# A change to a kernel

A Trainium2 kernel in Tile. Each change is traced through the code before it is run; then its result is given, and at the end why.

## The inputs

From the reference program:

~~~python
D_MODEL = 1024
BATCH = 1
SEQ = 1024
DEPTH = 1
N_META = 16
GRID_W = 64
M_HEADS = 4
M_DV = 256
M_DK = 128
M_INNER = M_HEADS * M_DV
M_CONV = 3
M_CHUNK = 64
NA_HEADS = 8
NA_DH = 64
NA_INNER = NA_HEADS * NA_DH
NA_WIN_H_MAX = 8
NA_WIN_W = 16
NA_SEG_W = NA_WIN_W
NA_REGION_W = 2 * NA_WIN_W
N_BRANCH = 2
D_FF = 4 * D_MODEL
EPS = 1e-6
NEG_LOG_GATE = -1e9
OFF_MX = 0
OFF_MO = OFF_MX + M_INNER
OFF_MG = OFF_MO + M_INNER
OFF_Q = OFF_MG + 4 * M_HEADS
OFF_K = OFF_Q + NA_INNER
OFF_V = OFF_K + NA_INNER
OFF_G = OFF_V + NA_INNER
D_IN_PROJ = OFF_G + N_BRANCH * D_MODEL
kernel_name = "hybrid_mlstm_natten_block"
_first_inputs = setup_inputs
_narrow_inputs = setup_inputs
~~~

The reference program's inputs, by name, type and shape:

~~~text
x: float32 [1, 1024, 1024]
meta_tokens: float32 [16, 1024]
norm1_g: float32 [1024]
w_in: float32 [1024, 5648]
mlstm_conv_w: float32 [3, 1, 1024]
mlstm_conv_b: float32 [1024]
mlstm_wq: float32 [4, 256, 128]
mlstm_wk: float32 [4, 256, 128]
mlstm_gate_b: float32 [4, 4]
mlstm_norm_g: float32 [4, 256]
mlstm_skip: float32 [1024]
na_q_norm_g: float32 [64]
na_k_norm_g: float32 [64]
na_rpb: float32 [8, 15, 31]
na_meta_bias: float32 [8, 16]
w_branch_a: float32 [1024, 1024]
w_branch_b: float32 [512, 1024]
w_out: float32 [1024, 1024]
norm2_g: float32 [1024]
w_ff1: float32 [1024, 4096]
w_ff2: float32 [4096, 1024]
~~~

## The kernel

This version passes the check below.

~~~python
from collections import deque
from contextlib import ExitStack
import numpy as np
import concourse.bass as bass
import concourse.tile as tile
from concourse import mybir
F32 = mybir.dt.float32
F32R = mybir.dt.float32r
AF = mybir.ActivationFunctionType
OP = mybir.AluOpType
PSUM = bass.MemoryType.PSUM
DRAM = bass.MemoryType.DRAM
D = 1024
S = 1024
NM = 16
L = S + NM
KC = 8
EPS = 1e-6
BIG = 1e30
NB3 = ((0, 352), (352, 352), (704, 336))
NB2 = ((NM, 512), (NM + 512, 512))
REG0 = (0, 8, 24, 32)
NSLOT = 46
C_G1, C_G2, C_CW, C_CB, C_NG, C_SK, C_GQ, C_GK, C_GB, NCOL = 0, 8, 16, 40, 48, 56, 64, 65, 66, 67
K_ID, K_ON, K_MF, K_MB, K_CM, NCON = 0, 128, 256, 384, 512, 544
class Filler:
    def __init__(self):
        self.jobs = deque()
        self.done = set()
        self.debt = 0.0
    def add(self, name, gen):
        self.jobs.append((name, gen))
    def _step(self):
        name, gen = self.jobs[0]
        try:
            return next(gen)
        except StopIteration:
            self.jobs.popleft()
            self.done.add(name)
            return 0.0
    def fill(self, us):
        self.debt += us
        while self.debt > 0 and self.jobs:
            self.debt -= self._step()
        if not self.jobs:
            self.debt = 0.0
    def need(self, name):
        while name not in self.done:
            self._step()
        self.debt = min(self.debt, 0.0)
class Weights:
    def __init__(self, nc, slot, raw, ahead):
        self.nc, self.slot, self.raw, self.ahead = nc, slot, raw, ahead
        self.srcs = []
        self.raws = {}
        self.parts = {}
        self.n_dma = 0
        self.n_split = 0
    def add(self, src, n):
        self.srcs.append((src, n))
        return len(self.srcs) - 1
    def load_to(self, i):
        while self.n_dma <= min(i, len(self.srcs) - 1):
            src, n = self.srcs[self.n_dma]
            t = self.raw(f"wr{self.n_dma}")
            dst = t[:, 0:n * src.shape[-1]]
            if n > 1:
                dst = dst.rearrange("p (a b) -> p a b", a=n)
            self.nc.sync.dma_start(dst, src)
            self.raws[self.n_dma] = (t, n * src.shape[-1])
            self.n_dma += 1
    def split_to(self, i):
        while self.n_split <= min(i, len(self.srcs) - 1):
            j = self.n_split
            self.load_to(j + self.ahead)
            t, w = self.raws.pop(j)
            h = self.slot(f"wh{j}", F32R)
            l = self.slot(f"wl{j}", F32R)
            self.nc.scalar.copy(h[:, 0:w], t[:, 0:w])
            self.nc.gpsimd.tensor_sub(l[:, 0:w], t[:, 0:w], h[:, 0:w].bitcast(F32))
            self.parts[j] = (h, l)
            self.n_split += 1
    def get(self, i, ahead=1):
        self.split_to(i + ahead)
        return self.parts.pop(i)
def build(tc, A, taps=None):
    nc = tc.nc
    taps = taps or {}
    V, SC, GP, PE = nc.vector, nc.scalar, nc.gpsimd, nc.tensor
    dma = nc.sync.dma_start
    ctx = ExitStack()
    def tap(name, ap):
        if name in taps:
            dma(taps[name], ap)
    cp = ctx.enter_context(tc.tile_pool(name="const", bufs=1))
    sp = ctx.enter_context(tc.tile_pool(name="slots", bufs=NSLOT))
    psg = ctx.enter_context(tc.tile_pool(name="psg", bufs=2, space=PSUM))
    psx = ctx.enter_context(tc.tile_pool(name="psx", bufs=6, space=PSUM))
    dp = ctx.enter_context(tc.tile_pool(name="scratch", bufs=1, space=DRAM))
    qp = ctx.enter_context(tc.tile_pool(name="tiny", bufs=8))
    def slot(name, dt=F32):
        return sp.tile([128, L], dt, name=name, tag="S")
    def bank(name="x"):
        return psx.tile([128, 512], F32, name=name, tag="x")
    def gbank(name="g"):
        return psg.tile([128, 512], F32, name=name, tag="g")
    def tiny(n=1, name="tn"):
        return qp.tile([128, 8], F32, name=name, tag="tiny")[:, 0:n]
    def mm3(out, ah, al, bh, bl, first, last):
        PE.matmul(out, ah, bh, start=first, stop=False)
        PE.matmul(out, ah, bl, start=False, stop=False)
        PE.matmul(out, al, bh, start=False, stop=last)
    cols = cp.tile([128, NCOL], F32, name="cols")
    con = cp.tile([128, NCON], F32, name="con")
    xt = [slot(f"x{t}") for t in range(8)]
    xmeta = slot("xmeta")
    dma(xt[0][:, 0:D], A["x"][0:128, :])
    dma(con, A["con"])
    dma(cols, A["cols"])
    for t in range(1, 8):
        dma(xt[t][:, 0:D], A["x"][t * 128:(t + 1) * 128, :])
    dma(xmeta[0:NM, 0:D], A["meta"])
    ident = con[:, K_ID:K_ID + 128]
    ones_blk = con[:, K_ON:K_ON + 128]
    eps_t = cp.tile([128, 1], F32, name="eps")
    V.memset(eps_t, EPS)
    def col(i):
        return cols[:, i:i + 1]
    F = Filler()
    W = Weights(nc, slot, slot, 1)
    def wcol(src, c0, kc, width=128):
        return W.add(src[:, c0:c0 + width].rearrange("(k p) c -> p k c", p=128), kc)
    def wrow(src, r0):
        return W.add(src[r0:r0 + 128, :], 1)
    def rstd(out, ss, n, p=128):
        m = ss.shape[-1]
        v = tiny(m, "rv")[0:p]
        a = tiny(m, "ra")[0:p]
        r = tiny(m, "rr")[0:p]
        V.tensor_scalar(v, ss, 1.0 / n, EPS, OP.mult, OP.add)
        SC.activation(a, v, AF.Sqrt)
        V.reciprocal(r, a)
        V.tensor_tensor(a, r, r, OP.mult)
        V.tensor_tensor(a, a, v, OP.mult)
        V.tensor_scalar(a, a, -0.5, 1.5, OP.mult, OP.add)
        V.tensor_tensor(out, r, a, OP.mult)
    w_in = A["w_in"]
    OFF_MO, OFF_MG, OFF_Q, OFF_K, OFF_V, OFF_G = 1024, 2048, 2064, 2576, 3088, 3600
    w_mx, w_mo, w_q, w_k, w_v = {}, {}, {}, {}, {}
    for j in (0, 1):
        w_mx[j] = wcol(w_in, j * 128, KC)
    for u in range(4):
        for j in (2 * u, 2 * u + 1):
            w_mo[j] = wcol(w_in, OFF_MO + j * 128, KC)
        if u < 3:
            for j in (2 * u + 2, 2 * u + 3):
                w_mx[j] = wcol(w_in, j * 128, KC)
    for u in range(4):
        w_q[u] = wcol(w_in, OFF_Q + u * 128, KC)
        w_k[u] = wcol(w_in, OFF_K + u * 128, KC)
        w_v[u] = wcol(w_in, OFF_V + u * 128, KC)
    w_gb = [wcol(w_in, OFF_G + D + j * 128, KC) for j in range(8)]
    w_b = [wcol(A["w_b"], j * 128, 4) for j in range(8)]
    w_ga = [wcol(w_in, OFF_G + j * 128, KC) for j in range(8)]
    w_a = [wcol(A["w_a"], j * 128, KC) for j in range(8)]
    w_o = [wrow(A["w_out"], k * 128) for k in range(8)]
    w_1, w_2 = {}, {}
    for f in range(5):
        w_1[f] = wcol(A["w_ff1"], f * 128, KC)
        if f > 0:
            w_2[f - 1] = wrow(A["w_ff2"], (f - 1) * 128)
    for g in range(1, 8):
        for f in range(4 * g + 1, 4 * g + 5):
            if f < 32:
                w_1[f] = wcol(A["w_ff1"], f * 128, KC)
            w_2[f - 1] = wrow(A["w_ff2"], (f - 1) * 128)
    W.load_to(1)
    wg_raw = slot("wg_raw")
    dma(wg_raw[:, 0:128].rearrange("p (k c) -> p k c", k=KC),
        w_in[:, OFF_MG:OFF_MG + 16].rearrange("(k p) c -> p k c", p=128))
    xh = [slot(f"xh{k}", F32R) for k in range(KC)]
    xl = [slot(f"xl{k}", F32R) for k in range(KC)]
    ss = cp.tile([128, 16], F32, name="ss1")
    rs = cp.tile([128, 16], F32, name="rs1")
    junk = slot("junk")
    for t in range(8):
        SC.activation(junk[:, 0:D], xt[t][:, 0:D], AF.Square, accum_out=ss[:, t:t + 1])
        rstd(rs[:, t:t + 1], ss[:, t:t + 1], D)
        V.tensor_scalar(xt[t][:, 0:D], xt[t][:, 0:D], rs[:, t:t + 1], None, OP.mult)
        if t == 3:
            SC.activation(junk[0:NM, 0:D], xmeta[0:NM, 0:D], AF.Square, accum_out=ss[0:NM, 8:9])
            rstd(rs[0:NM, 8:9], ss[0:NM, 8:9], D, NM)
            V.tensor_scalar(xmeta[0:NM, 0:D], xmeta[0:NM, 0:D], rs[0:NM, 8:9], None, OP.mult)
            pm = bank("pm")
            for k in range(KC):
                PE.transpose(pm[:, k * NM:(k + 1) * NM], xmeta[0:NM, k * 128:(k + 1) * 128], ident[0:NM, 0:NM])
            for k in range(KC):
                SC.activation(xh[k][:, 0:NM], pm[:, k * NM:(k + 1) * NM], AF.Copy, scale=col(C_G1 + k))
                V.scalar_tensor_tensor(xl[k][:, 0:NM], pm[:, k * NM:(k + 1) * NM], col(C_G1 + k),
                                       xh[k][:, 0:NM].bitcast(F32), OP.mult, OP.subtract)
        if t % 4 == 3:
            n0 = NM + (t // 4) * 512
            for k in range(KC):
                pt = bank("pt")
                for i in range(4):
                    PE.transpose(pt[:, i * 128:(i + 1) * 128], xt[t - 3 + i][:, k * 128:(k + 1) * 128], ident)
                SC.activation(xh[k][:, n0:n0 + 512], pt, AF.Copy, scale=col(C_G1 + k))
                V.scalar_tensor_tensor(xl[k][:, n0:n0 + 512], pt, col(C_G1 + k),
                                       xh[k][:, n0:n0 + 512].bitcast(F32), OP.mult, OP.subtract)
    def gemm_in(wi, blocks, evac, ks=KC, act=(xh, xl), off=0):
        wh, wl = W.get(wi)
        for b, (n0, n) in enumerate(blocks):
            ps = gbank()
            for k in range(ks):
                c = slice(k * 128, (k + 1) * 128)
                mm3(ps[:, 0:n], wh[:, c], wl[:, c], act[0][k][:, n0 - off:n0 - off + n],
                    act[1][k][:, n0 - off:n0 - off + n], k == 0, k == ks - 1)
                yield 3 * n * 0.000422
            evac(b, n0, n, ps[:, 0:n])
    xm = {}
    def job_xm(j):
        xm[j] = slot(f"xm{j}")
        yield from gemm_in(w_mx[j], NB3, lambda b, n0, n, ps: SC.copy(xm[j][:, n0:n0 + n], ps))
    tmo = {}
    def job_mo(j):
        tmo[j] = slot(f"tmo{j}")
        yield from gemm_in(w_mo[j], NB2, lambda b, n0, n, ps: SC.activation(
            tmo[j][:, n0 - NM:n0 - NM + n], ps, AF.Tanh, scale=0.5))
    msp = ExitStack()
    mp = msp.enter_context(tc.tile_pool(name="m", bufs=2))
    gi = slot("gi")
    def job_gates():
        wgf = slot("wgf")
        V.memset(wgf[:, 0:1024], 0.0)
        gv = wgf[:, 0:1024].rearrange("p (k c) -> p k c", k=KC)
        rv = wg_raw[:, 0:128].rearrange("p (k c) -> p k c", k=KC)
        for src, dst in ((0, 0), (4, 64), (8, 32), (12, 96)):
            V.tensor_copy(gv[:, :, dst:dst + 4], rv[:, :, src:src + 4])
        gh, gl = slot("gh", F32R), slot("gl", F32R)
        SC.copy(gh[:, 0:1024], wgf[:, 0:1024])
        V.tensor_sub(gl[:, 0:1024], wgf[:, 0:1024], gh[:, 0:1024].bitcast(F32))
        for n0, n in NB3:
            ps = gbank()
            for k in range(KC):
                c = slice(k * 128, (k + 1) * 128)
                mm3(ps[:, 0:n], gh[:, c], gl[:, c], xh[k][:, n0:n0 + n], xl[k][:, n0:n0 + n], k == 0, k == KC - 1)
                yield 3 * n * 0.000422
            SC.activation(gi[:, n0:n0 + n], ps[:, 0:n], AF.Identity, bias=col(C_GB))
    F.add("gates", job_gates())
    for j in (0, 1):
        F.add(f"xm{j}", job_xm(j))
    for u in range(4):
        for j in (2 * u, 2 * u + 1):
            F.add(f"mo{j}", job_mo(j))
        if u < 3:
            for j in (2 * u + 2, 2 * u + 3):
                F.add(f"xm{j}", job_xm(j))
    F.need("gates")
    R = 36
    tm = cp.tile([128, 8, 2, 4, 4], F32, name="tm")
    kam = cp.tile([NM, 4], F32, name="kam")
    decb = cp.tile([128, 8, 8], F32, name="decb")
    rowd = dp.tile([8, S], F32, name="rowd")
    decd = dp.tile([8, 8], F32, name="decd")
    def gate_math():
        li, ff, e1, lf, d0, b, m = (slot(f"gt{i}") for i in range(7))
        rev = slice(L - 1, NM - 1, -1)
        V.tensor_copy(li[0:R, 0:L], gi[0:R, 0:L])
        V.tensor_copy(ff[0:R, 0:L], gi[64:64 + R, 0:L])
        V.memset(li[32:36, 0:NM], -1e9)
        V.tensor_copy(li[32:36, NM:L], gi[32:36, rev])
        V.tensor_copy(ff[32:36, NM:L], gi[96:100, rev])
        SC.activation(e1[0:R, :], ff[0:R, :], AF.Abs)
        SC.activation(e1[0:R, :], e1[0:R, :], AF.Exp, scale=-1.0)
        SC.activation(e1[0:R, :], e1[0:R, :], AF.Ln, bias=1.0)
        V.scalar_tensor_tensor(lf[0:R, :], ff[0:R, :], 0.0, e1[0:R, :], OP.min, OP.subtract)
        V.memset(lf[32:36, 0:NM], 0.0)
        GP.memset(d0[0:R, :], 1.0)
        GP.memset(d0[0:R, 0:1], 0.0)
        GP.memset(d0[0:R, NM:L].rearrange("p (c t) -> p c t", t=128)[:, :, 0:1], 0.0)
        yield
        V.tensor_tensor_scan(b[0:R, :], d0[0:R, :], lf[0:R, :], 0.0, OP.mult, OP.add)
        V.tensor_tensor_scan(m[0:R, :], lf[0:R, :], li[0:R, :], 0.0, OP.add, OP.max)
        yield
        ch = lambda t: t[0:R, NM:L].rearrange("p (c t) -> p c t", t=128)
        bend = ch(b)[:, :, 127:128]
        mnew = ch(m)[:, :, 127:128]
        mprev = m[0:R, NM - 1:L - 1].rearrange("p (c t) -> p c t", t=128)[:, :, 0:1]
        ra, w, ka, g = e1, ff, d0, lf
        V.tensor_sub(ra[0:R, :], b[0:R, :], m[0:R, :])
        V.tensor_tensor(ch(w), ch(ra), mprev.to_broadcast([R, 8, 128]), OP.add)
        SC.activation(ch(w), ch(w), AF.Exp)
        V.tensor_sub(li[0:R, :], li[0:R, :], b[0:R, :])
        dl = mp.tile([R, 8, 1], F32, name="dl", bufs=1)
        V.tensor_sub(dl, bend, mnew)
        V.tensor_tensor(ch(ka), ch(li), dl.to_broadcast([R, 8, 128]), OP.add)
        dm = mp.tile([R, 1], F32, name="dm", bufs=1)
        V.tensor_sub(dm, b[0:R, NM - 1:NM], m[0:R, NM - 1:NM])
        V.tensor_scalar(ka[0:R, 0:NM], li[0:R, 0:NM], dm, None, OP.add)
        SC.activation(ka[0:R, :], ka[0:R, :], AF.Exp)
        dc = mp.tile([R, 8, 1], F32, name="dc", bufs=1)
        V.tensor_add(dc, dl, mprev)
        SC.activation(dc, dc, AF.Exp)
        SC.activation(g[0:R, :], m[0:R, :], AF.Exp, scale=-1.0)
        yield
        t1, t2, rn = slot("t1"), slot("t2"), gi
        GP.memset(t1[:, 0:S], 0.0)
        GP.memset(t2[:, 0:S], 0.0)
        for dst, p, src in ((rn, 0, ra), (t1, 0, li), (t1, 64, ka), (t2, 0, w), (t2, 64, g)):
            V.tensor_copy(dst[p:p + 4, 0:S], src[0:4, NM:L])
            GP.tensor_copy(dst[p + 32:p + 36, 0:S], src[32:36, rev])
        dma(rowd[0:4, :], rn[0:4, 0:S])
        dma(rowd[4:8, :], rn[32:36, 0:S])
        dma(decd[0:4, :], dc[0:4].rearrange("p c o -> p (c o)"))
        dma(decd[4:8, :], dc[32:36].rearrange("p c o -> p (c o)"))
        dma(decb.rearrange("p a b -> p (a b)"),
            decd.rearrange("a b -> (a b)").rearrange("(o n) -> o n", o=1).to_broadcast([128, 64]))
        yield
        pk = bank("pk")
        PE.transpose(pk[0:NM, 0:R], ka[0:R, 0:NM], ident[0:R, 0:R])
        V.tensor_copy(kam, pk[0:NM, 0:4])
        for i, tt in enumerate((t1, t2)):
            for c4 in range(2):
                pt = bank("pt")
                for c in range(4):
                    PE.transpose(pt[:, c * 128:(c + 1) * 128], tt[:, (c4 * 4 + c) * 128:(c4 * 4 + c + 1) * 128], ident)
                V.tensor_copy(tm[:, c4 * 4:c4 * 4 + 4, i],
                              pt.rearrange("p (c g r) -> p c g r", c=4, g=4)[:, :, :, 0:4])
        yield
    gm = gate_math()
    ya = {}
    sx = {}
    def conv(u, e):
        j = 2 * u + e
        x_, c_ = xm[j], slot(f"xc{j}")
        SC.activation(c_, x_, AF.Identity, scale=col(C_CW + 8 + j), bias=col(C_CB + j))
        V.scalar_tensor_tensor(c_[:, 1:L], x_[:, 0:L - 1], col(C_CW + j), c_[:, 1:L], OP.mult, OP.add)
        V.scalar_tensor_tensor(c_[:, 0:L - 1], x_[:, 1:L], col(C_CW + 16 + j), c_[:, 0:L - 1], OP.mult, OP.add)
        t_ = slot(f"xt{j}")
        SC.activation(t_, c_, AF.Tanh, scale=0.5)
        V.scalar_tensor_tensor(c_, t_, 1.0, c_, OP.add, OP.mult)
        h_, l_ = slot(f"xch{j}", F32R), slot(f"xcl{j}", F32R)
        V.tensor_copy(h_, c_)
        V.tensor_sub(l_, c_, h_.bitcast(F32))
        sx[j] = c_
        return h_, l_
    def head(u):
        wr = mp.tile([128, 4, 128], F32, name="wqkr", tag="wqkr", bufs=1)
        dma(wr[:, 0:2], A["wq"][u].rearrange("(e p) d -> p e d", p=128))
        dma(wr[:, 2:4], A["wk"][u].rearrange("(e p) d -> p e d", p=128))
        wqk = slot(f"wqk{u}", F32R)
        wv = wqk[:, 0:1024].rearrange("p (l a d) -> p l a d", l=2, a=4)
        SC.copy(wv[:, 0], wr)
        GP.tensor_sub(wv[:, 1], wr, wv[:, 0].bitcast(F32))
        F.need(f"xm{2 * u + 1}")
        vh = [slot(f"vh{u}{i}", F32R) for i in range(2)]
        vl = [slot(f"vl{u}{i}", F32R) for i in range(2)]
        va = lambda t: t.rearrange("p (c e) -> p c e", c=4)
        vmh = mp.tile([NM, 260], F32R, name="vmh", tag="vmh", bufs=1)
        vml = mp.tile([NM, 260], F32R, name="vml", tag="vml", bufs=1)
        for i in range(2):
            GP.memset(va(vh[i])[:, :, 256:257].bitcast(F32), 1.0)
            GP.memset(va(vh[i])[:, :, 257:260].bitcast(F32), 0.0)
            GP.memset(va(vl[i])[:, :, 256:260].bitcast(F32), 0.0)
        GP.memset(vmh[:, 256:257].bitcast(F32), 1.0)
        GP.memset(vmh[:, 257:260].bitcast(F32), 0.0)
        GP.memset(vml[:, 256:260].bitcast(F32), 0.0)
        xc = [conv(u, 0)]
        F.fill(2)
        xc.append(conv(u, 1))
        F.fill(3)
        for c2 in range(4):
            pt = bank("pt")
            for c in range(2):
                for e in range(2):
                    c0 = NM + (c2 * 2 + c) * 128
                    PE.transpose(pt[:, (c * 2 + e) * 128:(c * 2 + e + 1) * 128], xm[2 * u + e][:, c0:c0 + 128], ident)
            dh = va(vh[c2 // 2])[:, (c2 % 2) * 2:(c2 % 2) * 2 + 2, 0:256]
            dl = va(vl[c2 // 2])[:, (c2 % 2) * 2:(c2 % 2) * 2 + 2, 0:256]
            pv = pt.rearrange("p (c e) -> p c e", c=2)
            SC.copy(dh, pv)
            V.tensor_sub(dl, pv, dh.bitcast(F32))
            F.fill(1)
        pt = bank("pt")
        for e in range(2):
            PE.transpose(pt[0:NM, e * 128:(e + 1) * 128], xm[2 * u + e][:, 0:NM], ident)
        SC.copy(vmh[:, 0:256], pt[0:NM, 0:256])
        V.tensor_sub(vml[:, 0:256], pt[0:NM, 0:256], vmh[:, 0:256].bitcast(F32))
        F.fill(4)
        qh, ql = slot(f"qh{u}", F32R), slot(f"ql{u}", F32R)
        for b in range(2):
            ps = bank("pq")
            for e in range(2):
                h_, l_ = xc[e]
                n = slice(NM + b * 512, NM + b * 512 + 512)
                mm3(ps, wv[:, 0, e], wv[:, 1, e], h_[:, n], l_[:, n], e == 0, e == 1)
            o = slice(b * 512, b * 512 + 512)
            SC.copy(qh[:, o], ps)
            V.tensor_sub(ql[:, o], ps, qh[:, o].bitcast(F32))
        kf = slot(f"kf{u}")
        for n0, n in NB3:
            ps = bank("pk")
            for e in range(2):
                h_, l_ = xc[e]
                mm3(ps[:, 0:n], wv[:, 0, 2 + e], wv[:, 1, 2 + e], h_[:, n0:n0 + n], l_[:, n0:n0 + n], e == 0, e == 1)
            SC.activation(kf[:, n0:n0 + n], ps[:, 0:n], AF.Copy, scale=0.25 * 128.0 ** -0.5)
        kh, kl = slot(f"kh{u}", F32R), slot(f"kl{u}", F32R)
        V.tensor_copy(kh, kf)
        GP.tensor_sub(kl, kf, kh.bitcast(F32))
        for _ in gm:
            F.fill(6)
        sa = []
        for d in range(2):
            r_ = slot(f"ra{u}{d}")
            dma(r_[:, 0:S], rowd[d * 4 + u:d * 4 + u + 1, :].to_broadcast([128, S]))
            k0 = (K_MF, K_MB)[d]
            mk = con[:, k0:k0 + 128].rearrange("p (o t) -> p o t", o=1).to_broadcast([128, 8, 128])
            rv = r_[:, 0:S].rearrange("p (c t) -> p c t", c=8)
            GP.tensor_tensor(rv, rv, mk, OP.add)
            for c in range(8):
                SC.activation(rv[:, c], rv[:, c], AF.Exp, bias=tm[:, c, 0, d, u:u + 1])
            sa.append(r_)
        F.fill(2)
        kt = slot(f"kt{u}")
        for c4 in range(2):
            pt = bank("pt")
            for c in range(4):
                c0 = NM + (c4 * 4 + c) * 128
                PE.transpose(pt[:, c * 128:(c + 1) * 128], kf[:, c0:c0 + 128], ident)
            SC.copy(kt[:, c4 * 512:(c4 + 1) * 512], pt)
        pm = bank("pm")
        PE.transpose(pm[0:NM, 0:128], kf[:, 0:NM], ident)
        kmh = mp.tile([NM, 128], F32R, name="kmh", tag="kmh", bufs=1)
        kml = mp.tile([NM, 128], F32R, name="kml", tag="kml", bufs=1)
        SC.activation(kmh, pm[0:NM, 0:128], AF.Copy, scale=kam[:, u:u + 1])
        V.scalar_tensor_tensor(kml, pm[0:NM, 0:128], kam[:, u:u + 1], kmh.bitcast(F32), OP.mult, OP.subtract)
        st = slot(f"st{u}")
        for c4 in range(2):
            ps = bank("ps")
            for c in range(4):
                c0 = (c4 * 4 + c) * 128
                sl, sm = slice(c0, c0 + 128), slice(NM + c0, NM + c0 + 128)
                mm3(ps[:, c * 128:(c + 1) * 128], kh[:, sm], kl[:, sm], qh[:, sl], ql[:, sl], True, True)
            SC.copy(st[:, c4 * 512:(c4 + 1) * 512], ps)
        F.fill(2)
        smh, sml = [], []
        for d in range(2):
            V.tensor_tensor(sa[d][:, 0:S], sa[d][:, 0:S], st[:, 0:S], OP.mult)
            h_, l_ = slot(f"smh{u}{d}", F32R), slot(f"sml{u}{d}", F32R)
            V.tensor_copy(h_[:, 0:S], sa[d][:, 0:S])
            (V, GP)[d].tensor_sub(l_[:, 0:S], sa[d][:, 0:S], h_[:, 0:S].bitcast(F32))
            smh.append(h_)
            sml.append(l_)
        F.fill(4)
        def kw(d, c):
            h_ = mp.tile([128, 128], F32R, name="kwh", tag=f"kwh{d}")
            l_ = mp.tile([128, 128], F32R, name="kwl", tag=f"kwl{d}")
            s = tm[:, c, 0, 2 + d, u:u + 1]
            src = kt[:, c * 128:(c + 1) * 128]
            SC.activation(h_, src, AF.Copy, scale=s)
            V.scalar_tensor_tensor(l_, src, s, h_.bitcast(F32), OP.mult, OP.subtract)
            return h_, l_
        def state(d, cprev, ps, i):
            c_ = mp.tile([128, 260], F32, name="C", tag=f"C{d}")
            if cprev is None:
                V.tensor_copy(c_[:, 0:258], ps[:, 0:258])
            else:
                V.scalar_tensor_tensor(c_[:, 0:258], cprev[:, 0:258], decb[:, d * 4 + u, i:i + 1], ps[:, 0:258],
                                       OP.mult, OP.add)
            h_ = mp.tile([128, 260], F32R, name="Ch", tag=f"Ch{d}")
            l_ = mp.tile([128, 260], F32R, name="Cl", tag=f"Cl{d}")
            SC.copy(h_[:, 0:258], c_[:, 0:258])
            GP.tensor_sub(l_[:, 0:258], c_[:, 0:258], h_[:, 0:258].bitcast(F32))
            return c_, h_, l_
        ht = [slot(f"ht{u}{i}") for i in range(2)]
        hv = [t[:, 0:1024].rearrange("p (c e) -> p c e", c=4) for t in ht]
        pu = bank("pu")
        mm3(pu[:, 0:258], kmh, kml, vmh[:, 0:258], vml[:, 0:258], True, True)
        st_f = state(0, None, pu, 0)
        C = [st_f, None]
        kws = [kw(0, 0), kw(1, 7)]
        seen = [False] * 8
        ssh = mp.tile([128, 8], F32, name="ssh", tag="ssh")
        rsh = mp.tile([128, 8], F32, name="rsh", tag="rsh")
        def finish(cs):
            for c in cs:
                jk = mp.tile([128, 256], F32, name="jk", tag="jk", bufs=1)
                SC.activation(jk, hv[c // 4][:, c % 4], AF.Square, accum_out=ssh[:, c:c + 1])
            for c in (cs[0], cs[2]):
                rstd(rsh[:, c:c + 2], ssh[:, c:c + 2], 256)
            for c in cs:
                V.tensor_scalar(hv[c // 4][:, c % 4], hv[c // 4][:, c % 4], rsh[:, c:c + 1], None, OP.mult)
        def finish2(cs):
            for e in range(2):
                j = 2 * u + e
                pt = bank("pt")
                for i, c in enumerate(cs):
                    PE.transpose(pt[:, i * 128:(i + 1) * 128], hv[c // 4][:, c % 4, e * 128:(e + 1) * 128], ident)
                for i in (0, 2):
                    n0 = cs[i] * 128
                    o = ya[j][:, n0:n0 + 256]
                    V.scalar_tensor_tensor(o, pt[:, i * 128:i * 128 + 256], col(C_NG + j), o, OP.mult, OP.add)
                    V.scalar_tensor_tensor(o, tmo[j][:, n0:n0 + 256], 1.0, o, OP.add, OP.mult)
        for i in range(8):
            pn, pu, pi = [], [], []
            cc = (i, 7 - i)
            for d in range(2):
                c = cc[d]
                s = slice(c * 128, (c + 1) * 128)
                v_h, v_l = va(vh[c // 4])[:, c % 4, 0:258], va(vl[c // 4])[:, c % 4, 0:258]
                p_ = bank("pn")
                mm3(p_[:, 0:258], smh[d][:, s], sml[d][:, s], v_h, v_l, True, True)
                pn.append(p_)
            for d in range(2):
                c = cc[d]
                v_h, v_l = va(vh[c // 4])[:, c % 4, 0:258], va(vl[c // 4])[:, c % 4, 0:258]
                p_ = None
                if i < 7:
                    p_ = bank("pu")
                    mm3(p_[:, 0:258], kws[d][0], kws[d][1], v_h, v_l, True, True)
                pu.append(p_)
            for d in range(2):
                s = slice(cc[d] * 128, (cc[d] + 1) * 128)
                p_ = None
                if C[d] is not None:
                    p_ = bank("pi")
                    mm3(p_[:, 0:258], qh[:, s], ql[:, s], C[d][1][:, 0:258], C[d][2][:, 0:258], True, True)
                pi.append(p_)
            nn = []
            for d in range(2):
                n_ = mp.tile([128, 258], F32, name="nn", tag=f"nn{d}")
                SC.copy(n_, pn[d][:, 0:258])
                nn.append(n_)
            if i < 7:
                nxt = []
                for d in range(2):
                    nxt.append(state(d, C[d][0] if C[d] else None, pu[d], i))
                    kws[d] = kw(d, (i + 1, 6 - i)[d])
            for d in range(2):
                c = cc[d]
                n_ = nn[d]
                if pi[d] is not None:
                    V.scalar_tensor_tensor(n_, pi[d][:, 0:258], tm[:, c, 1, d, u:u + 1], n_, OP.mult, OP.add)
                a = tiny(1, "da")
                den = n_[:, 256:257]
                V.tensor_scalar(a, den, tm[:, c, 1, 2 + d, u:u + 1], None, OP.max)
                V.scalar_tensor_tensor(a, den, -1.0, a, OP.mult, OP.max)
                V.reciprocal(a, a)
                o = hv[c // 4][:, c % 4]
                if seen[c]:
                    V.scalar_tensor_tensor(o, n_[:, 0:256], a, o, OP.mult, OP.add)
                else:
                    V.tensor_scalar(o, n_[:, 0:256], a, None, OP.mult)
                    seen[c] = True
            if i < 7:
                C = nxt
            if i == 0:
                for e in range(2):
                    j = 2 * u + e
                    ya[j] = sx.pop(j)[:, NM:L]
                    GP.tensor_scalar(ya[j], ya[j], col(C_SK + j), 0.5, OP.mult, OP.mult)
            F.fill(2.6)
            if i == 5:
                F.need(f"mo{2 * u + 1}")
                finish((2, 3, 4, 5))
            if i == 6:
                finish2((2, 3, 4, 5))
        finish((0, 1, 6, 7))
        F.fill(4)
        finish2((0, 1, 6, 7))
        for j in (2 * u, 2 * u + 1):
            tap(f"ya{j}", ya[j][:, 0:S])
    rpbd = dp.tile([4, 16, 8, 480], F32, name="rpbd")
    mbias = cp.tile([128, 8, NM], F32, name="mbias")
    def bias_prep():
        dma(mbias.rearrange("p h m -> p (h m)"),
            A["mbias"].rearrange("h m -> (h m)").rearrange("(o n) -> o n", o=1).to_broadcast([128, 128]))
        GP.tensor_scalar(mbias, mbias, -1.0, 1.0, OP.mult, OP.mult)
        for i in range(4):
            t_ = slot(f"rb{i}")
            tv = t_[0:64, 0:960]
            dma(tv, A["rpb"][:, i * 960:(i + 1) * 960])
            tv = tv.rearrange("p (a c) -> p a c", c=32)
            cm = con[0:64, K_CM:K_CM + 32].rearrange("p (o c) -> p o c", o=1).to_broadcast([64, 30, 32])
            V.scalar_tensor_tensor(tv, tv, -1.0, cm, OP.mult, OP.add)
            dma(rpbd.rearrange("s c h n -> (s c) h n")[:, 2 * i:2 * i + 2],
                t_[0:64, 0:960].rearrange("p (h n) -> p h n", h=2))
    NAT = {}
    def job_na(u):
        qf = slot(f"nqf{u}")
        yield from gemm_in(w_q[u], NB2, lambda b, n0, n, ps: SC.copy(qf[:, n0 - NM:n0 - NM + n], ps))
        kf = slot(f"nkf{u}")
        yield from gemm_in(w_k[u], NB3, lambda b, n0, n, ps: SC.copy(kf[:, n0:n0 + n], ps))
        NAT[u] = (qf, kf)
    def job_nb(u):
        qf, kf = NAT.pop(u)
        vf = slot(f"nvf{u}")
        gv = gemm_in(w_v[u], NB3, lambda b, n0, n, ps: SC.copy(vf[:, n0:n0 + n], ps))
        sq, sk = slot(f"nsq{u}"), slot(f"nsk{u}")
        GP.tensor_tensor(sq[:, 0:S], qf[:, 0:S], qf[:, 0:S], OP.mult)
        SC.activation(sk, kf, AF.Square)
        for _ in range(8):
            yield next(gv)
        for s_, blocks in ((sq, ((0, 512), (512, 512))), (sk, NB3)):
            for n0, n in blocks:
                ps = bank("pr")
                PE.matmul(ps[:, 0:n], ones_blk, s_[:, n0:n0 + n], start=True, stop=True)
                SC.activation(s_[:, n0:n0 + n], ps[:, 0:n], AF.Ln, scale=1.0 / 64, bias=eps_t)
            yield 1.7
        SC.activation(sq[:, 0:S], sq[:, 0:S], AF.Exp, scale=-0.5)
        SC.activation(sk, sk, AF.Exp, scale=-0.5)
        for _ in range(6):
            yield next(gv)
        qh, ql = slot(f"nqh{u}", F32R), slot(f"nql{u}", F32R)
        kh, kl = slot(f"nkh{u}", F32R), slot(f"nkl{u}", F32R)
        qn = slot(f"nqn{u}")
        V.tensor_scalar(qf[:, 0:S], qf[:, 0:S], col(C_GQ), -0.125, OP.mult, OP.mult)
        for h_ in range(2):
            c = slice(h_ * 512, h_ * 512 + 512)
            V.tensor_tensor(
                qn[:, c].rearrange("p (s r c) -> p r s c", s=4, r=8),
                qf[:, c].rearrange("p (r s c) -> p r s c", s=4, r=8),
                sq[:, c].rearrange("p (r s c) -> p r s c", s=4, r=8), OP.mult)
        V.tensor_copy(qh[:, 0:S], qn[:, 0:S])
        GP.tensor_sub(ql[:, 0:S], qn[:, 0:S], qh[:, 0:S].bitcast(F32))
        V.scalar_tensor_tensor(kf, kf, col(C_GK), sk, OP.mult, OP.mult)
        V.tensor_copy(kh, kf)
        GP.tensor_sub(kl, kf, kh.bitcast(F32))
        yield from gv
        vs = [slot(f"nvs{u}{i}") for i in range(2)]
        vr = vf[:, NM:L].rearrange("p (r c) -> p r c", c=64)
        for s_ in range(4):
            V.tensor_copy(vs[s_ // 2][:, (s_ % 2) * 512:(s_ % 2) * 512 + 512].rearrange("p (r c) -> p r c", c=32),
                          vr[:, :, REG0[s_]:REG0[s_] + 32])
        pm = bank("pm")
        PE.transpose(pm[0:NM, 0:128], vf[:, 0:NM], ident)
        vm = cp.tile([NM, 2, 128], F32R, name="vm", tag="vm", bufs=2)
        SC.copy(vm[:, 0], pm[0:NM, 0:128])
        V.tensor_sub(vm[:, 1], pm[0:NM, 0:128], vm[:, 0].bitcast(F32))
        NAT[u] = (qh, ql, kh, kl, vs, vm)
    yb = {}
    def na_pair(u):
        F.need(f"nb{u}")
        qh, ql, kh, kl, vs, vm = NAT.pop(u)
        yb[u] = slot(f"yb{u}")
        tiles = [(s_, h_) for s_ in range(4) for h_ in range(2)]
        vreg, smat, pts = {}, {}, {}
        def s0(i):
            s_, h_ = tiles[i]
            if h_ == 0:
                pv = bank("pv")
                for j in range(4):
                    PE.transpose(pv[:, j * 128:(j + 1) * 128],
                                 vs[s_ // 2][:, (s_ % 2) * 512 + j * 128:(s_ % 2) * 512 + (j + 1) * 128], ident)
                v_ = slot(f"vreg{u}{s_}", F32R)
                SC.copy(v_[:, 0:512], pv)
                V.tensor_sub(v_[:, 512:1024], pv, v_[:, 0:512].bitcast(F32))
                vreg[s_] = v_
            bt = BT[i % 2]
            r0s = []
            for r in range(8):
                gr = h_ * 8 + r
                r0 = min(max(gr - 4, 0), 8)
                dr0 = r0 - gr + 7
                k0 = (r0 - 4 * h_) * 32
                dma(bt[r * 16:(r + 1) * 16, 0:2, k0:k0 + 256],
                    rpbd[s_, :, 2 * u:2 * u + 2, dr0 * 32:dr0 * 32 + 256])
            GP.tensor_copy(bt[:, 0:2, 384:400], mbias[:, 2 * u:2 * u + 2, :])
            out = []
            for hd in range(2):
                p = slice(hd * 64, hd * 64 + 64)
                ps = bank("ps")
                q_ = slice(h_ * 512 + s_ * 128, h_ * 512 + s_ * 128 + 128)
                kv = lambda t: t[p, NM:L].rearrange("p (r c) -> p r c", c=64)[:, 4 * h_:4 * h_ + 12,
                                                                              REG0[s_]:REG0[s_] + 32]
                mm3(ps[:, 0:384], qh[p, q_], ql[p, q_], kv(kh), kv(kl), True, True)
                mm3(ps[:, 384:400], qh[p, q_], ql[p, q_], kh[p, 0:NM], kl[p, 0:NM], True, True)
                out.append(ps)
            smat[i] = out
        def s1(i):
            P = PT_[i % 2]
            bt = BT[i % 2]
            mn = tiny(2, "mn")
            sm = tiny(2, "sm")
            for hd in range(2):
                V.tensor_tensor_reduce(P[:, hd, 0:400], smat[i][hd][:, 0:400], bt[:, hd, 0:400], 1.0, 3e38,
                                       OP.add, OP.min, mn[:, hd:hd + 1])
                SC.activation(P[:, hd, 0:400], P[:, hd, 0:400], AF.Exp, bias=mn[:, hd:hd + 1], scale=-1.0,
                              accum_out=sm[:, hd:hd + 1])
            V.reciprocal(sm, sm)
            for hd in range(2):
                GP.tensor_scalar(P[:, hd, 0:400], P[:, hd, 0:400], sm[:, hd:hd + 1], 1.0, OP.mult, OP.mult)
        def s2(i):
            P = PT_[i % 2]
            th, tl = slot(f"pth{u}{i}", F32R), slot(f"ptl{u}{i}", F32R)
            for hd in range(2):
                ps = bank("pp")
                for b in range(4):
                    PE.transpose(ps[:, b * 128:(b + 1) * 128], P[:, hd, b * 128:(b + 1) * 128], ident)
                c = slice(hd * 512, hd * 512 + 512)
                SC.copy(th[:, c], ps)
                V.tensor_sub(tl[:, c], ps, th[:, c].bitcast(F32))
            pts[i] = (th, tl)
        def s3(i):
            s_, h_ = tiles[i]
            th, tl = (t[:, 0:1024].rearrange("p (h b q) -> p h b q", h=2, b=4) for t in pts.pop(i))
            v_ = vreg[s_]
            ps = bank("po")
            po = ps[:, 0:256].rearrange("p (h q) -> p h q", h=2)
            for b in range(3):
                c = (h_ + b) * 128
                mm3(po, v_[:, c:c + 128], v_[:, 512 + c:512 + c + 128], th[:, :, b, :], tl[:, :, b, :], b == 0, False)
            mm3(po, vm[:, 0], vm[:, 1], th[0:NM, :, 3, :], tl[0:NM, :, 3, :], False, True)
            for hd in range(2):
                p = slice(hd * 64, hd * 64 + 64)
                o = yb[u][p, h_ * 512:h_ * 512 + 512].rearrange("p (r c) -> p r c", c=64)[:, :, s_ * 16:s_ * 16 + 16]
                SC.copy(o, ps[p, hd * 128:hd * 128 + 128].rearrange("p (r c) -> p r c", c=16))
        n = len(tiles)
        for i in range(n + 2):
            if i < n:
                s0(i)
            if 0 <= i - 1 < n:
                s2(i - 1)
            if i < n:
                s1(i)
            F.fill(1.9)
            if 0 <= i - 2 < n:
                s3(i - 2)
            F.fill(1.9)
        tap(f"yb{u}", yb[u][:, 0:S])
    bias_prep()
    for u in range(3):
        head(u)
    F.add("na0", job_na(0))
    head(3)
    msp.close()
    F.add("nb0", job_nb(0))
    NP = ctx.enter_context(tc.tile_pool(name="nap", bufs=1))
    for u in range(1, 4):
        F.add(f"na{u}", job_na(u))
        F.add(f"nb{u}", job_nb(u))
    gate = {}
    def job_g(wi, key):
        gate[key] = slot(f"g{key}")
        yield from gemm_in(wi, NB2, lambda b, n0, n, ps: SC.activation(
            gate[key][:, n0 - NM:n0 - NM + n], ps, AF.Tanh, scale=0.5))
    for j in range(8):
        F.add(f"gb{j}", job_g(w_gb[j], f"b{j}"))
    BT = [NP.tile([128, 2, 400], F32, name=f"bt{i}") for i in range(2)]
    PT_ = [NP.tile([128, 2, 512], F32, name=f"P{i}") for i in range(2)]
    for i in range(2):
        GP.memset(BT[i], BIG)
        GP.memset(PT_[i][:, :, 400:512], 0.0)
    for u in range(4):
        na_pair(u)
    def split(src, name):
        h_, l_ = slot(name + "h", F32R), slot(name + "l", F32R)
        SC.copy(h_[:, 0:S], src[:, 0:S])
        GP.tensor_sub(l_[:, 0:S], src[:, 0:S], h_[:, 0:S].bitcast(F32))
        return h_, l_
    ybs = []
    for u in range(4):
        ybs.append(split(yb[u], f"yb{u}"))
        F.fill(6)
    for j in range(8):
        F.need(f"gb{j}")
    def run(gen):
        for _ in gen:
            pass
    def ev_b(j):
        def ev(b, n0, n, ps):
            o = gate[f"b{j}"][:, n0:n0 + n]
            V.scalar_tensor_tensor(o, o, 1.0, ps, OP.add, OP.mult)
        return ev
    NBS = ((0, 512), (512, 512))
    for j in range(8):
        run(gemm_in(w_b[j], NBS, ev_b(j), 4, ([t[0] for t in ybs], [t[1] for t in ybs])))
    yas = []
    for j in range(8):
        run(job_g(w_ga[j], f"a{j}"))
        if j >= 5:
            for _ in range(2):
                yas.append(split(ya[len(yas)], f"ya{len(yas)}"))
    while len(yas) < 8:
        yas.append(split(ya[len(yas)], f"ya{len(yas)}"))
    mh = [[slot(f"mh{h_}{i}", F32R) for i in range(4)] for h_ in range(2)]
    ml = [[slot(f"ml{h_}{i}", F32R) for i in range(4)] for h_ in range(2)]
    def ev_a(j):
        def ev(b, n0, n, ps):
            ga, gb = gate[f"a{j}"][:, n0:n0 + n], gate[f"b{j}"][:, n0:n0 + n]
            V.scalar_tensor_tensor(ga, ga, 1.0, ps, OP.add, OP.mult)
            V.scalar_tensor_tensor(ga, gb, 2.0, ga, OP.mult, OP.add)
            c = slice((j % 2) * 512, (j % 2) * 512 + 512)
            h_, l_ = mh[b][j // 2][:, c], ml[b][j // 2][:, c]
            SC.copy(h_, ga)
            GP.tensor_sub(l_, ga, h_.bitcast(F32))
        return ev
    for j in range(8):
        run(gemm_in(w_a[j], NBS, ev_a(j), 8, ([t[0] for t in yas], [t[1] for t in yas])))
    W.split_to(w_o[7])
    wo = [W.parts.pop(w_o[k]) for k in range(8)]
    h2 = []
    zh = [[None] * 4 for _ in range(2)]
    zl = [[None] * 4 for _ in range(2)]
    zs = {}
    def norm2(t):
        jk = slot("jk2")
        SC.activation(jk[:, 0:D], h2[t][:, 0:D], AF.Square, accum_out=ss[:, t:t + 1])
        rstd(rs[:, t:t + 1], ss[:, t:t + 1], D)
        V.tensor_scalar(jk[:, 0:D], h2[t][:, 0:D], rs[:, t:t + 1], None, OP.mult)
        zs[t] = jk
    def zt(h_, k):
        pt = bank("pt")
        for i in range(4):
            PE.transpose(pt[:, i * 128:(i + 1) * 128], zs[h_ * 4 + i][:, k * 128:(k + 1) * 128], ident)
        if k % 2 == 0:
            zh[h_][k // 2] = slot(f"zh{h_}{k}", F32R)
            zl[h_][k // 2] = slot(f"zl{h_}{k}", F32R)
        c = slice((k % 2) * 512, (k % 2) * 512 + 512)
        a, b = zh[h_][k // 2][:, c], zl[h_][k // 2][:, c]
        SC.activation(a, pt, AF.Copy, scale=col(C_G2 + k))
        V.scalar_tensor_tensor(b, pt, col(C_G2 + k), a.bitcast(F32), OP.mult, OP.subtract)
    for t in range(8):
        xr = slot(f"xr{t}")
        dma(xr[:, 0:D], A["x"][t * 128:(t + 1) * 128, :])
        h_ = slot(f"h2{t}")
        for n in range(2):
            ps = gbank()
            c = slice(n * 512, n * 512 + 512)
            for k in range(8):
                m = slice((k % 2) * 512 + (t % 4) * 128, (k % 2) * 512 + (t % 4) * 128 + 128)
                mm3(ps, mh[t // 4][k // 2][:, m], ml[t // 4][k // 2][:, m], wo[k][0][:, c], wo[k][1][:, c],
                    k == 0, k == 7)
            V.scalar_tensor_tensor(h_[:, c], ps, 0.25, xr[:, c], OP.mult, OP.add)
        h2.append(h_)
        norm2(t)
        if t in (5, 6):
            for k in range((t - 5) * 4, (t - 5) * 4 + 4):
                zt(0, k)
    z2 = {}
    def ff1_half(f, wh, wl, n):
        ps = gbank()
        for k in range(8):
            c = slice(k * 128, (k + 1) * 128)
            m = slice((k % 2) * 512, (k % 2) * 512 + 512)
            mm3(ps, wh[:, c], wl[:, c], zh[n][k // 2][:, m], zl[n][k // 2][:, m], k == 0, k == 7)
        if n == 0:
            z2[f] = (slot(f"z2h{f}", F32R), slot(f"z2l{f}", F32R))
        r = slot("r")
        c = slice(n * 512, n * 512 + 512)
        h_, l_ = z2[f][0][:, c], z2[f][1][:, c]
        SC.activation(r[:, 0:512], ps, AF.Relu)
        V.tensor_tensor(r[:, 512:1024], r[:, 0:512], r[:, 0:512], OP.mult)
        SC.activation(h_, r[:, 0:512], AF.Square)
        V.tensor_sub(l_, r[:, 512:1024], h_.bitcast(F32))
    w1s = {}
    w2s = {}
    def ff1(f):
        wh, wl = w1s.pop(f) if f in w1s else W.get(w_1[f], 2)
        for n in range(2):
            ff1_half(f, wh, wl, n)
    def ff2(g, last):
        fs = range(4 * g, 4 * g + 4)
        for f in fs:
            w2s[f] = W.get(w_2[f], 0)
        for t in range(8):
            for n in range(2):
                ps = bank("pf")
                c = slice(n * 512, n * 512 + 512)
                for f in fs:
                    a, b = z2[f]
                    m = slice(t * 128, t * 128 + 128)
                    mm3(ps, a[:, m], b[:, m], w2s[f][0][:, c], w2s[f][1][:, c], f == 4 * g, f == 4 * g + 3)
                V.tensor_add(h2[t][:, c], h2[t][:, c], ps)
                if last:
                    dma(A["out"][t * 128:(t + 1) * 128, c], h2[t][:, c])
        for f in fs:
            z2.pop(f)
            w2s.pop(f)
    for k in range(8):
        zt(1, k)
    for f in range(4):
        ff1(f)
    for g in range(8):
        if g < 7:
            ff1(4 * g + 4)
        ff2(g, g == 7)
        if g < 7:
            for f in range(4 * g + 5, 4 * g + 8):
                ff1(f)
    ctx.close()
def layout(inp):
    f = lambda n: np.ascontiguousarray(np.asarray(inp[n]))
    out = {}
    out["x"] = f("x").reshape(S, D)
    out["meta"] = f("meta_tokens")
    out["w_in"] = f("w_in")
    out["w_a"] = f("w_branch_a")
    out["w_b"] = f("w_branch_b")
    out["w_out"] = f("w_out")
    out["w_ff1"] = f("w_ff1")
    out["w_ff2"] = f("w_ff2")
    out["wq"] = f("mlstm_wq")
    out["wk"] = f("mlstm_wk")
    out["mbias"] = f("na_meta_bias")
    cols = np.zeros((128, NCOL), np.float32)
    pk = lambda a: a.reshape(-1, 128).T
    cols[:, C_G1:C_G1 + 8] = pk(f("norm1_g"))
    cols[:, C_G2:C_G2 + 8] = pk(f("norm2_g"))
    cols[:, C_CW:C_CW + 24] = pk(f("mlstm_conv_w").reshape(3 * 1024))
    cols[:, C_CB:C_CB + 8] = pk(f("mlstm_conv_b"))
    cols[:, C_NG:C_NG + 8] = pk(f("mlstm_norm_g").reshape(1024))
    cols[:, C_SK:C_SK + 8] = pk(f("mlstm_skip"))
    cols[:, C_GQ] = np.tile(f("na_q_norm_g"), 2)
    cols[:, C_GK] = np.tile(f("na_k_norm_g"), 2)
    gb = f("mlstm_gate_b")
    for i, p in enumerate((0, 64, 32, 96)):
        cols[p:p + 4, C_GB] = gb[i]
    out["cols"] = cols
    con = np.zeros((128, NCON), np.float32)
    con[:, K_ID:K_ID + 128] = np.eye(128, dtype=np.float32)
    con[0:64, K_ON:K_ON + 64] = 1.0
    con[64:128, K_ON + 64:K_ON + 128] = 1.0
    i = np.arange(128)
    con[:, K_MF:K_MF + 128] = np.where(i[None, :] >= i[:, None], 0.0, -BIG)
    con[:, K_MB:K_MB + 128] = np.where(i[None, :] <= i[:, None], 0.0, -BIG)
    qc = (np.arange(4)[:, None] * 16 + np.arange(16)[None, :]).reshape(64, 1)
    kc = (np.repeat(np.array(REG0), 16)[:, None] + np.arange(32)[None, :])
    w0 = np.clip(qc - 8, 0, 48)
    ok = (kc >= w0) & (kc < w0 + 16)
    con[0:64, K_CM:K_CM + 32] = np.where(ok, 0.0, BIG)
    out["con"] = con
    dc = np.clip(kc - qc, -15, 15) + 15
    rpb = f("na_rpb")[:, :, dc]
    out["rpb"] = np.ascontiguousarray(rpb.transpose(2, 0, 1, 3)).reshape(64, 8 * 15 * 32)
    return out
def kernel(**inputs):
    import concourse.bacc as bacc
    from concourse.bass_utils import run_bass_kernel_spmd
    arrays = layout(inputs)
    nc = bacc.Bacc("TRN2", target_bir_lowering=False, num_devices=1, dynamic_dma_scratch_size=1024)
    aps = {n: nc.dram_tensor(n, a.shape, mybir.dt.from_np(a.dtype), kind="ExternalInput").ap()
           for n, a in arrays.items()}
    aps["out"] = nc.dram_tensor("out", (S, D), F32, kind="ExternalOutput").ap()
    with tile.TileContext(nc) as tc:
        build(tc, aps)
    r = run_bass_kernel_spmd(nc, [arrays], core_ids=[0])
    return np.asarray(r.results[0]["out"]).reshape(1, S, D)
~~~

## The check

Each version is built for the chip and then run in the instruction-level simulator with its race detector on. The run must end, and the outputs must be finite and agree with the reference within bounds. A version can fail by a data race, a semaphore race, a deadlock, NaN or inf, wrong values, a read of memory that it has not written, or a refusal by the build. The simulator fills memory that was never written with NaN and refuses most reads of bytes that still belong to an earlier tile. Tile gives a tile its slot at its first write; tiles of one tag take their slots in the order in which the code first writes them, while other ready work may be reordered; a deadlock over slots is found when the kernel is built.

## Change 1, to the kernel above

~~~diff
--- before.py
+++ after.py
@@ -611,8 +611,10 @@
         SC.activation(sk, sk, AF.Exp, scale=-0.5)
         for _ in range(6):
             yield next(gv)
-        qh, ql = slot(f"nqh{u}", F32R), slot(f"nql{u}", F32R)
         kh, kl = slot(f"nkh{u}", F32R), slot(f"nkl{u}", F32R)
+        V.scalar_tensor_tensor(kf, kf, col(C_GK), sk, OP.mult, OP.mult)
+        V.tensor_copy(kh, kf)
+        GP.tensor_sub(kl, kf, kh.bitcast(F32))
         qn = slot(f"nqn{u}")
         V.tensor_scalar(qf[:, 0:S], qf[:, 0:S], col(C_GQ), -0.125, OP.mult, OP.mult)
         for h_ in range(2):
@@ -621,11 +623,10 @@
                 qn[:, c].rearrange("p (s r c) -> p r s c", s=4, r=8),
                 qf[:, c].rearrange("p (r s c) -> p r s c", s=4, r=8),
                 sq[:, c].rearrange("p (r s c) -> p r s c", s=4, r=8), OP.mult)
+        yield next(gv)
+        qh, ql = slot(f"nqh{u}", F32R), slot(f"nql{u}", F32R)
         V.tensor_copy(qh[:, 0:S], qn[:, 0:S])
         GP.tensor_sub(ql[:, 0:S], qn[:, 0:S], qh[:, 0:S].bitcast(F32))
-        V.scalar_tensor_tensor(kf, kf, col(C_GK), sk, OP.mult, OP.mult)
-        V.tensor_copy(kh, kf)
-        GP.tensor_sub(kl, kf, kh.bitcast(F32))
         yield from gv
         vs = [slot(f"nvs{u}{i}") for i in range(2)]
         vr = vf[:, NM:L].rearrange("p (r c) -> p r c", c=64)
@@ -652,7 +653,7 @@
                 for j in range(4):
                     PE.transpose(pv[:, j * 128:(j + 1) * 128],
                                  vs[s_ // 2][:, (s_ % 2) * 512 + j * 128:(s_ % 2) * 512 + (j + 1) * 128], ident)
-                v_ = slot(f"vreg{u}{s_}", F32R)
+                v_ = NP.tile([128, 1024], F32R, name="vreg", tag="vreg", bufs=2)
                 SC.copy(v_[:, 0:512], pv)
                 V.tensor_sub(v_[:, 512:1024], pv, v_[:, 0:512].bitcast(F32))
                 vreg[s_] = v_
@@ -692,7 +693,8 @@
                 GP.tensor_scalar(P[:, hd, 0:400], P[:, hd, 0:400], sm[:, hd:hd + 1], 1.0, OP.mult, OP.mult)
         def s2(i):
             P = PT_[i % 2]
-            th, tl = slot(f"pth{u}{i}", F32R), slot(f"ptl{u}{i}", F32R)
+            th = NP.tile([128, 1024], F32R, name="pth", tag="pth", bufs=1)
+            tl = NP.tile([128, 1024], F32R, name="ptl", tag="ptl", bufs=1)
             for hd in range(2):
                 ps = bank("pp")
                 for b in range(4):
@@ -735,7 +737,8 @@
     head(3)
     msp.close()
     F.add("nb0", job_nb(0))
-    NP = ctx.enter_context(tc.tile_pool(name="nap", bufs=1))
+    nsp = ExitStack()
+    NP = nsp.enter_context(tc.tile_pool(name="nap", bufs=1))
     for u in range(1, 4):
         F.add(f"na{u}", job_na(u))
         F.add(f"nb{u}", job_nb(u))
@@ -753,6 +756,12 @@
         GP.memset(PT_[i][:, :, 400:512], 0.0)
     for u in range(4):
         na_pair(u)
+    nsp.close()
+    LP = ctx.enter_context(tc.tile_pool(name="late", bufs=1))
+    W.raw = lambda name: LP.tile([128, 1024], F32, name=name, tag="wr", bufs=3)
+    W.ahead = 2
+    def late(name, dt=F32):
+        return LP.tile([128, 1024], dt, name=name, tag="r", bufs=4)
     def split(src, name):
         h_, l_ = slot(name + "h", F32R), slot(name + "l", F32R)
         SC.copy(h_[:, 0:S], src[:, 0:S])
@@ -783,14 +792,17 @@
                 yas.append(split(ya[len(yas)], f"ya{len(yas)}"))
     while len(yas) < 8:
         yas.append(split(ya[len(yas)], f"ya{len(yas)}"))
-    mh = [[slot(f"mh{h_}{i}", F32R) for i in range(4)] for h_ in range(2)]
-    ml = [[slot(f"ml{h_}{i}", F32R) for i in range(4)] for h_ in range(2)]
+    mh = [[None] * 4 for _ in range(2)]
+    ml = [[None] * 4 for _ in range(2)]
     def ev_a(j):
         def ev(b, n0, n, ps):
             ga, gb = gate[f"a{j}"][:, n0:n0 + n], gate[f"b{j}"][:, n0:n0 + n]
             V.scalar_tensor_tensor(ga, ga, 1.0, ps, OP.add, OP.mult)
             V.scalar_tensor_tensor(ga, gb, 2.0, ga, OP.mult, OP.add)
             c = slice((j % 2) * 512, (j % 2) * 512 + 512)
+            if j % 2 == 0:
+                new = late if j == 0 else slot
+                mh[b][j // 2], ml[b][j // 2] = new(f"mh{b}{j}", F32R), new(f"ml{b}{j}", F32R)
             h_, l_ = mh[b][j // 2][:, c], ml[b][j // 2][:, c]
             SC.copy(h_, ga)
             GP.tensor_sub(l_, ga, h_.bitcast(F32))
@@ -846,7 +858,7 @@
             mm3(ps, wh[:, c], wl[:, c], zh[n][k // 2][:, m], zl[n][k // 2][:, m], k == 0, k == 7)
         if n == 0:
             z2[f] = (slot(f"z2h{f}", F32R), slot(f"z2l{f}", F32R))
-        r = slot("r")
+        r = late("r")
         c = slice(n * 512, n * 512 + 512)
         h_, l_ = z2[f][0][:, c], z2[f][1][:, c]
         SC.activation(r[:, 0:512], ps, AF.Relu)
~~~

### Trace

1. The diff, in order.
 - `job_nb`: the k normalisation and split (`kh`, `kl`, tag "S") move before `qn`. A `yield next(gv)` is added, and `qh, ql` are allocated after it.
 - `s0`: `vreg` leaves tag "S" for pool "nap", tag "vreg", [128,1024] F32R, bufs=2.
 - `s2`: `th`, `tl` leave tag "S" for tags "pth" and "ptl" in "nap", bufs=1 each.
 - The "nap" pool is entered on `nsp`, which closes after the four `na_pair` calls.
 - New pool "late": `W.raw` takes tag "wr" with 3 buffers, `W.ahead = 2`, and `late` is tag "r" with 4 buffers.
 - `mh`/`ml` are allocated inside `ev_a`, from `late` when j == 0 and from `slot` otherwise. `r` in `ff1_half` comes from `late`.
 - `NSLOT` stays 46.

2. `job_nb` order. `kf` is complete from `job_na`, and `sk` has its Exp from `SC.activation(sk, sk, AF.Exp, scale=-0.5)` above the moved lines. `kh` is written whole by `V.tensor_copy(kh, kf)` before `kl` reads it. `qn` is filled for columns 0:1024 by the two `h_` passes before the copy to `qh`. The generator `gv` yields 3 blocks x 8 = 24 times. The job takes 8 + 6 + 1 = 15, so `next(gv)` cannot raise StopIteration, and `yield from gv` takes the remaining 9. VectorE sees SBUF operands that all start at partition 0. This hunk closes.

3. `vreg` with two buffers. The first writes come at i = 0, 2, 4, 6. At i = 4 the third tile takes the slot of `vreg[0]`, whose readers are `s3(0)` (i = 2) and `s3(1)` (i = 3), both traced earlier. At i = 6 the fourth takes the slot of `vreg[1]`, read by `s3(2)` and `s3(3)` at i = 4 and 5. The next pair's first tile takes the slot of `vreg[2]`, read by `s3(4)` and `s3(5)`. Columns 0:512 are written by `SC.copy` and 512:1024 by `V.tensor_sub`. `s3` reads `c` up to (1+2)*128+128 = 512 and 512+512 = 1024, so every read is written.

4. `pth`/`ptl` with one buffer. At i = 2 the code runs `s0(2)`, `s2(1)`, `s1(2)`, `s3(0)`. Does `s2(1)` wait for `s3(0)`, which is traced later? Yes: `SC.copy(th[:, c], ps)` of `s2(1)` needs the slot that `s3(0)` still reads. The question is whether `s3(0)` needs anything from the blocked copies.
 - Its matmuls need `th`/`tl` of tile 0, `vreg[0]`, `vm` and a bank "po".
 - The two "pp" banks of `s2(1)` are held by the blocked copies. The two "ps" banks of `s0(2)` are freed by `s1(2)`, which uses `PT_[0]` and `BT[0]`; `s2(1)` uses `PT_[1]`.
 - The x tag has 6 banks, so "po" is obtainable. Even a "pm" held for `vm` leaves three.

 The transposes of `s2(1)` are not themselves blocked, and the scheduler may take other ready work past the waiting ACT copy. The release therefore needs only PE work that can run. The last case, i = 8 with `s2(7)` before `s3(6)`, has the same form. It costs overlap but shows no cycle.

5. `W.raw` after the change. `split_to` calls `load_to(j + 2)` before it pops j, so raws j, j+1 and j+2 are live. That is three tiles for three buffers, and the load of j+3 waits for the split of j, traced before it. Raws loaded before the switch are held in `self.raws` as slot tiles and are still valid. Widths are n*128 with n at most 8, or 1024 for `wrow`, so [128,1024] is enough. No fault.

6. `late` "r". At j = 0, `ev_a` runs for b = 0 and b = 1 and takes `mh00`, `ml00`, `mh10`, `ml10`: four tiles for four buffers. Their last readers are the output projection matmuls of t = 0..3 and t = 4..7. The first `r` is traced after that loop, in `ff1(0)`. Each half 0:512 is written at even j and 512:1024 at odd j, so all reads are written. `r[:, 0:512]` and `r[:, 512:1024]` are both written before use. Closes.

7. Pool lifetimes. `nsp.close()` follows the last `na_pair`. The pending "gb" jobs use tag "S" and PSUM only. `BT` and `PT_` have no later reader. "late" is opened after the close, so it may reuse that region, and the stack order is kept.

8. Space, since pool "nap" has grown by 8192 + 4096 + 4096 = 16384 bytes. Bytes per partition, with rows padded to 32:
 - slots: 46 x 1040 x 4 = 191360.
 - const: cols 288, con 2176, eps 32, ss1 64, rs1 64, tm 1024, kam 32, decb 256, mbias 512, vm 2 x 1024 = 2048. Sum 6496.
 - tiny: 8 x 32 = 256.
 - Permanent total: 191360 + 6496 + 256 = 198112.

9. The limit. The Trainium skill, in its SBUF page, gives 224 KiB = 229376 bytes active per partition on trn2, less the DMA descriptor scratch. The kernel reduces that scratch with `dynamic_dma_scratch_size=1024`, which leaves 228352 if the setting is bytes per partition, as the default 16 KiB carveout is.

10. Phase "m", as a test of the count: wqkr 2048, vmh and vml 2112, dl/dm/dc 96, kmh and kml 1024, kwh/kwl 4 x 2 x 512 = 4096, C 2 x 2 x 1056 = 4224, Ch/Cl 4 x 2 x 1056 = 8448, nn 2 x 2 x 1056 = 4224, ssh/rsh 128, jk 1024. The sum is 27424, and 198112 + 27424 = 225536, under 228352. This agrees with the passing kernel.

11. Phase "nap" after the change: BT 2 x 3200 = 6400, PT_ 2 x 4096 = 8192, vreg 2 x 4096 = 8192, pth 4096, ptl 4096. The sum is 30976, and 198112 + 30976 = 229088. That is 736 bytes over 228352. Could padding be the cause? Without any padding in const the saving is 20 + 28 + 16 = 64 bytes, giving 229024, still 672 over. Before the change this phase was 198112 + 14592 = 212704.

12. Phase "late": 3 x 4096 + 4 x 4096 = 28672, total 226784, which fits. Only "nap" exceeds the limit. Could "nap" be smaller? `BT` and `PT_` are each two tiles live at once, and all sizes are literal in the code, so no.

13. Weighing. The dependencies, generator counts and buffer rotations close. The riskiest of them, one-buffer `pth`, is resolved by the later `s3` matmuls. The space total of the "nap" phase does not close: 229088 against 228352, independent of any schedule and met at build time. The remaining doubt is whether the scratch really takes 1024 bytes of every partition, since 229088 lies under the bare 229376. The forecast is a build refusal for lack of SBUF.

Verdict before the run: the build refuses it (chance of passing: 27 in 100).

### Result

The version was refused by the build.

~~~text
ValueError: Not enough space for pool "nap" with 30.25 kb per partition, max_allocated=0 in MemoryType.SB. There was 29.375 kb per partition left
  Pool allocated at kernel.py:741
  line 958, in kernel: build(tc, aps)
  line 903, in build: ctx.close()
~~~

## Trying a fix

Step 11 found this fault: its 30976 bytes are the message's 30.25 kb for pool "nap". The 29.375 kb left are 30080 bytes, so 896 are missing. `tm`, `kam` and `decb` have no reader after `head(3)`; moving them to `mp` frees 1312 permanent bytes.

~~~diff
--- before.py
+++ after.py
@@ -258,7 +258,7 @@
     F.need("gates")
     R = 36
-    tm = cp.tile([128, 8, 2, 4, 4], F32, name="tm")
-    kam = cp.tile([NM, 4], F32, name="kam")
-    decb = cp.tile([128, 8, 8], F32, name="decb")
+    tm = mp.tile([128, 8, 2, 4, 4], F32, name="tm", bufs=1)
+    kam = mp.tile([NM, 4], F32, name="kam", bufs=1)
+    decb = mp.tile([128, 8, 8], F32, name="decb", bufs=1)
     rowd = dp.tile([8, S], F32, name="rowd")
     decd = dp.tile([8, 8], F32, name="decd")
~~~

The space for "nap" rises from 30080 to 31392 bytes against 30976, leaving 416. Phase "m" keeps its total, since const loses what `mp` gains, and "late" needs only 28672. Every use of the three tiles precedes `msp.close()`. The remaining risk is a fault that the refusal hid, chiefly a slot deadlock around the one-buffer `pth` and `ptl`; the dependencies traced there show no cycle. Chance of passing: 80 in 100.

The patched version passed the check.

The passing run confirms that 1312 bytes moved out of "const" let "nap" fit, and that the slot deadlock named in the forecast does not occur in the check; the patched version was not run on a chip. The patch cures the fault and keeps every part of the change. It gives up nothing that the printed lines show. The two masks in `con`, read only by `head`, are another place: 1024 bytes. The 416 spare bytes are arithmetic, not printed by the run.

## Why change 1 failed

The rule comes from the message: a pool must fit in what the pools open beside it leave per partition. Before the change "nap" held only `BT` and `PT_`, 14592 bytes, because `vreg`, `th` and `tl` used slots already counted in `NSLOT`. The change gave them bytes of their own and left `NSLOT` at 46. "m" does not count here, since `msp.close()` comes before "nap" opens.

On a chip. The build refuses this version, so no program exists and nothing reaches a chip.

The trace in hindsight. The forecast was right, and step 11 decided it with a pool size that the message confirms. False in detail: step 11, "736 bytes over 228352", and its "still 672 over"; step 13 repeats "229088 against 228352". The shortage is 896, and on the trace's permanent total of 198112 the limit is 228192. Step 9's limit rested on a reading of the scratch setting, marked as such; the missing 160 bytes are not explained by the printed code. Step 7's "use tag "S" and PSUM only" is false too: a "gb" job that starts after `W.raw` is switched may load weights into tag "wr" of "late". It touches nothing of "nap", so that step's conclusion about the close stands. Step 12's "so no" answers only whether the tiles of "nap" can shrink; the patched version left them alone and lowered the permanent total. The refusal settles step 13's doubt whether the bare 229376 was available, but says nothing of the buffer rotations of steps 3 and 4. The patched version keeps them and passed, so their conclusions hold in the check.

To carry over. When tiles move from a shared slot tag into a separate pool while the slot count stays, add up that pool with every pool open beside it, and look for permanent tiles whose last reader has already run.
